# A change to a kernel

A Trainium2 kernel in raw Bass. Each change is traced through the code before it is run; then its result is given, and at the end why.

## The inputs

From the reference program:

~~~python
D_MODEL = 1024
BATCH = 1
SEQ = 512
DEPTH = 2
CHUNK = 64
Q_BLOCK = 128
RMS_EPS = 1e-6
ROPE_THETA = 500000.0
MLA_ROPE_THETA = 10000.0
MACARON_WEIGHT = 0.5
N_MOD = 9
D_FF = 2816
FOX_HEADS = 8
FOX_HD = 64
FOX_GATE_BIAS = 3.0
DSA_HEADS = 8
DSA_HD = 64
DSA_ROT = DSA_HD // 4
IDX_HEADS = 4
IDX_HD = 64
IDX_ROT = IDX_HD // 4
DSA_TOPK_MAX = 256
MLA_HEADS = 8
MLA_NOPE = 128
MLA_ROPE = 64
MLA_V = 128
MLA_Q_LORA = 384
MLA_KV_LORA = 256
MLA_DOWN = MLA_Q_LORA + MLA_KV_LORA + MLA_ROPE
HYB_SIZES = (FOX_HEADS * FOX_HD, FOX_HEADS * FOX_HD, FOX_HEADS * FOX_HD, FOX_HEADS,
             DSA_HEADS * DSA_HD, DSA_HEADS * DSA_HD, DSA_HEADS * DSA_HD,
             IDX_HEADS * IDX_HD, IDX_HEADS, IDX_HD)
HYB_IN = sum(HYB_SIZES)
HYB_OUT = FOX_HEADS * FOX_HD + DSA_HEADS * DSA_HD
N_EVEN = (DEPTH + 1) // 2
N_ODD = DEPTH // 2
D_FF_2 = 4 * D_MODEL
EPS = 1e-6
NEG_BIG = -1e30
M_HEADS = 4
M_DIM = D_MODEL // 16
M_WIDTH = M_HEADS * M_DIM
M_CONV = 4
M_CHUNK = 128
def setup_inputs(seed=0):
    out = dict(first_inputs(seed))
    for name, value in second_inputs(seed + 1).items():
        if name != "x":
            out[name + "_2"] = value
    return out
def setup_inputs(seed=0):
    import zlib
    import numpy as np
    out = dict(_drawn_inputs(seed))
    spreads = {}
    factors = {'norm_g': 5.083,
     'fox_b_f': 3.504,
     'mla_q_norm': 8.0,
     'mla_kv_norm': 8.0,
     'mlstm_norm_g_2': 8.0,
     'diff_q_norm_g_2': 7.515,
     'diff_k_norm_g_2': 7.57,
     'diff_subln_g_2': 4.37,
     'hgrn_lb_param_2': 3.283,
     'hgrn_norm_g_2': 8.0}
    for name, (base, spread) in spreads.items():
        noise = np.random.default_rng([zlib.crc32(name.encode()), seed]).standard_normal(out[name].shape)
        drawn = base * np.exp(spread * noise) if base else spread * noise
        out[name] = __import__('jax').numpy.asarray(drawn.astype(out[name].dtype))
    for name, factor in factors.items():
        out[name] = (out[name] * factor).astype(out[name].dtype)
    return out
~~~

## The kernel

This version passes the check below. Parts that the changes do not touch are left out, as marked.

~~~python
import math
from contextlib import ExitStack
import numpy as np
import concourse.bass as bass
from concourse import mybir
F32 = mybir.dt.float32
F32R = mybir.dt.float32r
I32 = mybir.dt.int32
U32 = mybir.dt.uint32
ALU = mybir.AluOpType
ACT = mybir.ActivationFunctionType
AX = mybir.AxisListType
# ... lines 13 to 18 left out
FC = FF // P
# ... lines 20 to 27 left out
FOX_H = 8
DSA_H = 8
# ... lines 30 to 32 left out
DUO_STEPS = (FOX_H + DSA_H) // 2 * 4
# ... lines 34 to 45 left out
def _offsets(table):
    off, n = {}, 0
    for name, width in table:
        off[name] = (n, width)
        n += width
# ... lines 51 to 58 left out
def slab_loop(eng, n, body, chains=(), unroll=RING, peel=None):
# ... lines 60 to 64 left out
    if turns >= 2:
        for ch, per in chains:
            ch.enter(per * unroll)
        with eng.Fori(0, turns) as it:
            for ch, _ in chains:
# ... lines 70 to 72 left out
        for ch, _ in chains:
# ... lines 74 to 95 left out
        self.cut = 0
# ... lines 97 to 125 left out
FQ, FK, DQ, DK, IQ, IK, GT, FV, DV = 0, 4, 8, 12, 16, 18, 19, 20, 24
# ... lines 127 to 130 left out
def build(nc, x, small, consts, consts2, pos, adab, w, out):
    with ExitStack() as ctx:
# ... lines 133 to 138 left out
        def sb(name, shape, dt=F32):
# ... lines 140 to 143 left out
        def over(name, shape, base, chunk=0):
# ... lines 145 to 147 left out
        big = sb("big", [P, 32, T])
        wk = sb("wk", [P, 6, T])
        tabs = sb("tabs", [P, 4, T])
        ring = sb("ring", [P, RING, SLAB])
        S = sb("S", [P, 2, T])
# ... lines 153 to 174 left out
        Z = nc.alloc_sbuf_tensor_at("Z", [P, 4, T], F32, offset=place["rt"])
        u_hi1 = over("u_hi1", [P, DC, T], "big", 28)
        u_hi2 = over("u_hi2", [P, DC, T], "wk")
        kv_high = over("kv_high", [P, 2, T], "wk", 4)
        cum_parts = over("cum_parts", [P, T], "sq")
        w_lo = over("w_lo", [P, RING, SLAB], "ring")
        w_hi = over("w_hi", [P, 2, SLAB], "S")
        big_r = over("big_r", [P, 32, T], "big")
        posi = big[:, 24, :].bitcast(I32)
        sqa = wk[:, 3, :]
        tmpf = tmp[:, :, :].rearrange("p a b -> p (a b)")
        cst2 = ada_in[:, :, :].rearrange("p a b -> p (a b)")
        gate_raw = cst2[:, NCONST2:NCONST2 + 64 * DEPTH].rearrange("p (l f c j) -> p l f c j", l=DEPTH, f=2, j=4)
        gate_flat = cst2[:, NCONST2:NCONST2 + 64 * DEPTH].rearrange("p (l i) -> p l i", l=DEPTH)
        gate_w = nc.alloc_sbuf_tensor_at("gate_w", [P, DEPTH, GATE_W], F32R, offset=place["ada_in"] + 4 * (NCONST2 + P))
        def gate_weights(l, c):
            return gate_w[:, l, 4 * c:4 * c + P]
        LP = [ctx.enter_context(nc.psum_tensor(f"LP{i}", [P, 2, T], F32)) for i in range(2)]
        XBS = ctx.enter_context(nc.psum_tensor("XB", [P, 4, T], F32))
        XB = [XBS[:, i, :] for i in range(4)]
        LPF = [t[:, :, :].rearrange("p a b -> p (a b)") for t in LP]
        sel40 = nc.alloc_sbuf_tensor_at("sel40", [P, T], F32R, offset=place["ada_in"] + 4 * (NCONST2 + T))
        selw = cst2[:, NCONST2 + 2 * T:NCONST2 + 2 * T + 32]
        seld = cst2[:, NCONST2 + 2 * T + 32:NCONST2 + 2 * T + 78]
        def half_sums(i, rows):
            return seld[:, 6 - 2 * i:6 - 2 * i + rows]
        def full_sums(i, rows):
            return selw[:, 21 - i:21 - i + rows]
        def halves_of(i):
            return sel40[0:40, i * P:(i + 1) * P]
        def qk_rows(i, r=slice(0, 40)):
            return big[r, 26 + i, :]
        def qk_parts(i, r=slice(0, 40)):
            return big_r[r, 29 - i, :]
        def mix_col(i, b=None, n=1):
            return ada_acc[:, 0:32] if b is None else ada_acc[:, 8 * b + i:8 * b + i + n]
        em_cols, mem_cols = ada_acc[:, 32:48], ada_acc[:, 48:64]
        def mem_col(cp, j, b):
            o = 4 * b + 2 * cp + j
            return mem_cols[:, o:o + 1]
        def memory_step(n):
            return n % 2, n // 2
        def gate_row(i):
            return big[0:4, (GI, GF)[i], :] if i < 2 else tmp[0:4, (i - 2) // 2, T * (i % 2):T * (i % 2) + T]
        def gate_rest(i):
            return big[32 * i:32 * i + 4, 27 + i, :]
        RQ, RKV = tabs[:, 0, :], tabs[:, 1, :]
        def latent_root(i, b=0, n=NB):
            return st[:, 16 + 4 * i + b:16 + 4 * i + b + n]
        def latent_high(c):
            return big_r[:, KN + c, :] if c < CKV else kv_high[:, c - CKV, :]
        def latent_squares(c):
            return Z[:, c, :] if c < 4 else tmpf[:, 1024:1536]
        AD = tmp[:, :, :].rearrange("p a (b t) -> p (a b) t", t=T)
        OD = [tabs[:, 0:3, :].rearrange("p a b -> p (a b)").rearrange("p (j t) -> p j t", j=2),
              wk[:, 0:3, :].rearrange("p a b -> p (a b)").rearrange("p (j t) -> p j t", j=2)]
        def cc(name, a=0, n=None):
            t, (o, wd) = (cst, COFF[name]) if name in COFF else (cst2, COFF2[name])
            return t[:, o + a:o + (wd if n is None else a + n)]
        rt4 = st[:, 54:58]
        R = tabs[:, 3, :]
        mean4, first4 = st[:, 0:4], st[:, 8:12]
        def square_home(c, late, second=False):
            if second:
                return tabs[:, 2 + c % 2, :] if c else rt[:, :]
            return sq[:, c % 2, :] if c else rstd[:, :] if late else sqa
        def square_bank(c):
            return XB[2 + c % 2][:, :] if 0 < c < DC - 2 else square_home(c, False)
        def root4(b=0, n=1):
            return st[:, 58 + b:58 + b + n]
        def cum_tile(hh):
            return big[:, IQ + hh - 4, :] if hh >= 4 else (rt[:, :], rstd[:, :], tabs[:, 0, :], tabs[:, 1, :])[hh]
        def hyb_row(i):
            return (sq[0:40, 0, :], sq[0:40, 1, :], rt[0:40, :])[i]
        gate_logs = XB[0][0:40, :]
        def idx_bank(n):
            return XB[3 * (n % 2)][:, 0:(n // IDX_H + 2) * P]
        masks = wk[:, 4, 0:2 * P]
        def key_gain(l):
            return st[:, 12 + l:13 + l]
# ... lines 255 to 261 stand in the diff
        def ones_row(rows, n=T):
            return cc("ones", 0, 1)[rows, :].to_broadcast([rows.stop - rows.start, n])
        def sp_(name, a=0, n=1):
            return sm[:, SOFF[name][0] + a:SOFF[name][0] + a + n]
        def blk(b):
            return slice(b * P, (b + 1) * P)
        def half(i):
            return slice(64 * (i % 2), 64 * (i % 2) + 64)
        def vals(c0, width):
            n = NB * width // T
            return big[:, c0:c0 + n, :].rearrange("p a b -> p (a b)").rearrange("p (t c) -> p t c", c=width)
        fv, dv = vals(FV, T), vals(DV, T)
        mv = [vals(MV + 2 * i, 256) for i in range(3)] + [tmpf[:, 0:1024].rearrange("p (t c) -> p t c", c=256)]
        xv, av, hv = vals(XV, 256), vals(AV, T), vals(HV, 256)
        def ffn_order(up, down, ada, more=0):
            return [(up + "a", FC // 2, DC * 256, ada, 1), (down + "a", DC, FC // 2 * P, more, 1),
                    (up + "b", FC // 2, DC * 256, ada, 1), (down + "b", DC, FC // 2 * P, 0, 1)]
        ORDER = ffn_order("gu00", "dn00", FC // 2, 2)
        ORDER += [("hyb", 10, DC * 256, 0, 1), ("hybv", 4, DC * 256, 0, 1), ("hybo", 4, DC * 256, 0, 1)]
        ORDER += ffn_order("gu01", "dn01", FC // 2) + ffn_order("gu10", "dn10", FC // 2)
        ORDER += [("mlad", 3, DC * 256, 0, 1), ("mlaq", 6, 3 * 256, 0, 1), ("mlak", 4, 2 * 256, 0, 1),
                  ("mlav", 4, 2 * 256, 0, 1), ("mlao", 4, DC * 256, 0, 1)]
        ORDER += ffn_order("gu11", "dn11", 0)
        for l in range(DEPTH):
            ORDER += [(f"in{l}", 10, DC * 256, 0, 1), (f"inv{l}", 4, DC * 256, 0, 1), (f"wo{l}", 4, DC * 256, 0, 1)]
            for part in "ab":
                ORDER += [(f"up{l}{part}", 8, DC * 256, 0, 1), (f"down{l}{part}", DC, 16 * P, 0, 1)]
        WIDTH = {name: (n, width, ada) for name, n, width, ada, _ in ORDER}
        CUT = {name for name, _, _, _, two in ORDER if two}
        CUT_SLABS, HIGH_HOME, slabs = [], [], 0
        HIGH_CHUNKS = {"hybo": (FK, FV), "mlao": (0, KN), "wo0": (AQ, AK, HQ, XQ), "wo1": (AQ, AK, HQ, XQ)}
        for name, n, width, _, two in ORDER:
            CUT_SLABS += [(slabs + k, width) for k in range(n if two else 0)]
            homes = HIGH_CHUNKS.get(name, ())
            HIGH_HOME += [(homes[k % len(homes)],) if homes else () for k in range(n if two else 0)]
# ... lines 297 to 302 stand in the diff
        def wo_cuts(q):
            return sum(BESIDE[0:q + 1])
        WO_N = WIDTH["hybo"][0]
        def normal_cuts(q):
            return q + 1 - wo_cuts(q)
        TURN = [sum(not home for home in HIGH_HOME[0:q]) % 2 for q in range(len(HIGH_HOME))]
        def home_before(q):
            same = [a for a in range(q) if HIGH_HOME[a] == HIGH_HOME[q] and (HIGH_HOME[q] or TURN[a] == TURN[q])]
            return CUT_SLABS[same[-1]][0] + 1 if same else 0
# ... lines 312 to 317 stand in the diff
            return w_hi[:, TURN[q], 0:width]
        def mixed_high(name, c):
            if name == "hybo":
                return big_r[:, FQ + c if c < 4 else DQ + c - 4, :]
            return big_r[:, QN + c if name == "mlao" else AV + c, :]
        def beside(pl, name):
            n, _, ada = WIDTH[name]
            return min(ada, N_ADA - (UP0 + 1) - pl.ada) if ada else 0
        def ada_batch(pl):
            first, end = pl.cols, UP0 + pl.ada + (UP0 + 1 + pl.ada == N_ADA)
            pl.cols = end
            return first, end - first
        def peeled(pl, name, n, n_ada):
            if name in SLAB_ORDER:
                return n
            return 4 if pl.slab == 0 or name in ("up0a", "up1a") else n_ada if 0 < n_ada < n else None
        SLAB_ORDER = {"hyb": HYB_ORDER, "in0": IN_ORDER, "in1": IN_ORDER}
        def ada_home(a):
            if a < FIRST:
                return big[:, 4 * a:4 * a + 4, :].rearrange("p a b -> p (a b)")
            return ada_in[:, a % 2, :]
        def first_ada(eng, a):
            if a < FIRST:
                eng.wait_ge(s(f"ada_first{a}"), 16)
            else:
                eng.wait_ge(s(f"ada_in{a % 2}"), 16)
            return ada_home(a)
        block = ctx.enter_context(nc.Block())
        @block.sync
        def _(sp):
            pl = Place(sp, s)
            def load_ada(a, it):
                if a < FIRST:
                    sp.dma_start(ada_home(a), w["ada"][a]).then_inc(s(f"ada_first{a}"), 16)
                    return
                if a >= FIRST + 2:
                    sp.wait_ge(s("ada_summed"), at(a - 1, it, RING))
                src = w["ada"][a] if isinstance(it, int) else w["ada"][it * RING + a]
                sp.dma_start(ada_in[:, a % 2, :], src).then_inc(s(f"ada_in{a % 2}"), 16)
            def load_first(slab):
                name, _, width, _, _ = ORDER[0]
                sp.dma_start(ring[:, slab, 0:width], w[name][slab]).then_inc(s(f"w_in{slab}"), 16)
            sp.dma_start(sm[:, :], small).then_inc(s("small_in"), 16)
            load_ada(0, 0)
            load_ada(1, 0)
            sp.dma_start(cst[:, 0:EARLY], consts[:, 0:EARLY]).then_inc(s("early_in"), 16)
            load_ada(2, 0)
            load_ada(3, 0)
            sp.dma_start(h[:, :, :], x).then_inc(s("x_in"), 16)
            load_ada(4, 0)
            load_ada(5, 0)
            load_ada(6, 0)
            load_first(0)
            load_ada(7, 0)
            sp.dma_start(modb[:, :], adab).then_inc(s("bias_in"), 16)
            load_first(1)
            sp.dma_start(posi, pos).then_inc(s("const_in"), 16)
            load_first(2)
            sp.dma_start(cst[:, EARLY:], consts[:, EARLY:]).then_inc(s("const_in"), 16)
            load_first(3)
            load_ada(UP0, 0)
            consts2_at = "gu11a"
            for name, n, width, _, _ in ORDER:
                n_ada = beside(pl, name)
                if name == consts2_at:
                    sp.wait_ge(s("ada_summed"), N_ADA)
                    sp.dma_start(cst2[:, 0:NCONST2], consts2).then_inc(s("const2_in"), 16)
                    for l in range(DEPTH):
                        cols = w[f"in{l}"][GATE_SLAB].rearrange("p (c f j) -> p c f j", f=2, j=P)
                        for i in range(2):
                            sp.dma_start(gate_raw[:, l, i, :, :], cols[:, :, i, 0:4]).then_inc(s("const2_in"), 16)
                def load(k, it):
                    slab = pl.slab + k
                    if slab >= RING:
                        sp.wait_ge(s("lin_done"), at(slab - RING + 1, it, RING))
                        src = w[name][SLAB_ORDER[name][k] if name in SLAB_ORDER else k] if isinstance(it, int) \
                            else w[name][it * RING + k]
                        sp.dma_start(ring[:, slab % RING, 0:width], src).then_inc(s(f"w_in{slab % RING}"), 16)
                    if k == 0 and pl.owed:
                        load_ada(UP0 + pl.ada, 0)
# ... lines 398 to 409 left out
        def _(pe):
# ... lines 411 to 419 left out
            def linear(name, kind, src, after=None, fresh=None, amid=None, between=None):
                n, width, _ = WIDTH[name]
# ... lines 422 to 428 left out
                def body(k, it):
# ... lines 430 to 433 left out
                    if cut:
# ... lines 435 to 438 left out
                        high, rest = w_high(pl.cut + k, width), w_lo[:, slot, 0:width]
                    else:
                        pe.wait_ge(s(f"w_in{slot}"), at(16 * (slab // RING + 1), it, 16))
                    r = ring[:, slot, 0:width]
# ... lines 443 to 446 left out
                    if kind == "down":
                        for c in range(width // P):
                            last = products(LP[p][:, 0, :], c, width // P, weights(blk(c)), src(c))
                    elif kind == "fm" and k == 0 and fresh is not None:
                        n_c = width // 256
# ... lines 452 to 469 left out
                    elif kind == "fm":
                        compact = name == "hyb" and k == 1
                        for c in range(width // 256):
                            for f, o in enumerate((64,) if compact else (0, P)):
                                last = products(LP[p][:, f, :], c, width // 256,
                                                weights(slice(c * 256 + o, c * 256 + o + P)), src(c))
                            if amid and c == width // 512 - 1:
                                amid(k)
                    else:
                        for b in range(NB):
                            for c in range(width // 256):
                                last = products(LPF[p][:, b * 256:(b + 1) * 256], c, width // 256,
# ... lines 482 to 496 left out
            def fill(n, bank=XB[3]):
                for _ in range(n):
# ... lines 499 to 553 left out
            def late_norm(twice=False, gates=None):
                fresh = Fresh(u_hi2, pl.ur, 2 if twice else 1, gates)
                pl.ur += DC
                return input_of(u_hi2), fresh
# ... lines 558 to 585 left out
            def diff_attention(l, val, beside):
                n_units = DIFF_H * NB
                p0, h0 = pl.prob, pl.head
                for n in range(n_units + 3):
# ... lines 590 to 596 left out
                    if 0 <= n - 2 < n_units:
# ... lines 598 to 601 left out
                        for b in range(qb + 1):
                            last = pe.transpose(XB[3][:, blk(b)], wk[:, 4 + i % 2, blk(b)], cc("ident"))
# ... lines 604 to 672 left out
            def fox_scores(g, qb, banks):
                W, d = (qb + 1) * P, slice(qb * P, (qb + 1) * P)
                for j in range(2):
                    mm(banks[j][:, 0:W], big[half(j), FQ + g, blk(qb)], big[half(j), FK + g, 0:W], stop=False)
# ... lines 677 to 736 left out
            linear("hybo", "fm", mixed("hybo"))
# ... lines 738 to 799 left out
            for l in range(DEPTH):
# ... lines 801 to 945 left out
                def weighted(n):
                    cp, b = memory_step(n)
                    pe.wait_ge(s("ms_ready"), u0 + n + 1)
                    sn = (S, ET)[n % 2]
# ... lines 950 to 980 left out
                for hh in range(3):
                    mix_sum(hh, wk[:, hh, :])
# ... lines 983 to 1047 left out
        def _(act):
# ... lines 1049 to 1051 left out
            def high(q, it=0):
                slab, width = CUT_SLABS[q]
# ... lines 1054 to 1057 left out
                f(used_part(q, w_high(q, width)), used_part(q, ring[:, slot, 0:width]), ACT.Copy).then_inc(s("w_high"), 1)
            def high_quarter(q, i):
                slab, width = CUT_SLABS[q]
                slot = slab % RING
                act.wait_ge(s(f"w_in{slot}"), 16 * (slab // RING + 1))
                f(quarter(w_high(q, width), i), quarter(ring[:, slot, :], i), ACT.Copy).then_inc(s("wo_high"), 1)
# ... lines 1064 to 1098 left out
            def late_chunk(c, gains, twice):
                f(u_hi2[:, c, :], h[:, c, :], ACT.Copy, scale=gains[:, c:c + 1]).then_inc(s("u_high"), 1)
# ... lines 1101 to 1181 left out
            def diff_attention(l, beside):
                n_units = DIFF_H * NB
                u0, p0 = 2 * l * n_units, pl.prob
                for n in range(n_units + 2):
                    if n < n_units:
# ... lines 1187 to 1191 left out
                        for m in range(2):
                            k = 2 * n + m
                            act.wait_ge(s("diff_max"), u0 + k + 1)
                            f(E[:, k % 4, 0:W], S[:, m, 0:W], ACT.Exp, scale=-1.0, bias=stat[:, k % 4, 0:1],
                              accum_out=stat[:, k % 4, 1:2]).then_inc(s("diff_exp"), 1)
                    if n >= 2:
                        i, W = n - 2, ((n - 2) % NB + 1) * P
                        act.wait_ge(s("transposed"), p0 + i + 1)
                        if i >= 2:
                            act.wait_ge(s("pv_done"), p0 + i - 1)
                        f(ET[:, i % 2, 0:W], XB[3][:, 0:W], ACT.Copy).then_inc(s("pt_done"), 1)
                    beside(n)
                pl.prob += n_units
            def duo_attention(pairs, beside=None, behind=None):
                n_steps = pairs * NB
                for n in range(n_steps + 2):
                    if n >= 2:
                        k, W = pl.duo + n - 2, ((n - 2) % NB + 1) * P
                        act.wait_ge(s("duo_transposed"), k + 1)
                        if k >= 2:
                            act.wait_ge(s("pv_duo"), k - 1)
                        pt = sq if k % 2 else ET
                        f(pt[:, :, 0:W], LP[1][:, :, 0:W], ACT.Copy).then_inc(s("duo_pt"), 1)
                    if n < n_steps:
                        k, W = pl.duo + n, (n % NB + 1) * P
                        for j in range(2):
                            e = 2 * (k % 2) + j
                            act.wait_ge(s("duo_max"), 2 * k + j + 1)
                            f(E[:, e, 0:W], duo_masked(k)[:, j, 0:W], ACT.Exp, scale=-1.0, bias=stat[:, e, 0:1],
                              accum_out=stat[:, e, 1:2]).then_inc(s("duo_exp"), 1)
                        if beside:
                            beside(n)
                    if behind:
                        behind(n)
                pl.duo += n_steps
            act.wait_ge(s("small_in"), 16)
            f(csil[:, :], sp_("cond", 0, DC), ACT.Silu).then_inc(s("cond_ready"), 1)
            act.wait_ge(s("early_in"), 16)
            act.wait_ge(s("x_in"), 16)
            ffn(0, 0, "gu00", "dn00")
            hrms()
            high(pl.cut + 1)
            high_input(u_hi1, (3 * 1) * DC)
            high(pl.cut + 2)
            def index_relus(first):
                for n in range(first, first + 2):
                    act.wait_ge(s("idx_done"), n + 1)
                    f(idx_bank(n), idx_bank(n), ACT.Relu, scale=0.125).then_inc(s("idx_relu"), 1)
            def hyb_take(k):
                g, c = pl.group + k, 2 * HYB_ORDER[k]
                act.wait_ge(s("lin_done"), pl.slab + k + 1)
                if c == IK:
                    o = LP[g % 2][:, 0, :]
                    f(sp_("foxb")[32:40, :], sp_("foxb")[0:8, :], ACT.Copy)
                    f(big[0:32, GT, :], o[64:96, :], ACT.Copy)
                    f(big[32:40, GT, :], o[64:72, :], ACT.Copy)
                    f(big[64:68, GT, :], o[96:100, :], ACT.Copy)
                    f(big[0:64, IK, :], o[0:64, :], ACT.Copy)
                    f(big[64:128, IK, :], o[0:64, :], ACT.Copy).then_inc(s(f"lin_taken{g % 2}"), 1)
                    return
                f(big[:, c:c + 2, :], LP[g % 2][:, :, :], ACT.Copy, scale=-0.125 if c in (FK, FK + 2, DK, DK + 2) else 1.0)\
                    .then_inc(s(f"lin_taken{g % 2}"), 1)
            def gates_and_index(k, it):
                if k == 9:
                    take_gates(0, [XB[1], XB[2]])
                if k >= 4:
                    index_relus(2 * (k - 4))
                hyb_take(k)
                if k == 2:
                    pl.got("gate_abs")
                    f(hyb_row(2), hyb_row(2), ACT.Exp, scale=-1.0).then_inc(s("scalar_chain"), 1)
                    pl.got("scalar_chain")
                    f(gate_logs, hyb_row(2), ACT.Ln, bias=1.0).then_inc(s("gate_ln"), 1)
            def take_gates(first, banks):
                for i, bank in enumerate(banks):
                    act.wait_ge(s("cum_spread"), first + i + 1)
                    f(cum_tile(first + i), bank[:, :], ACT.Copy).then_inc(s("cum_taken"), 1)
            def values_beside(k, it):
                if k < 3:
                    take_gates(2 + 2 * k, [XB[1], XB[2]])
            layer("hyb", gates_and_index)
            layer("hybv", values_beside, last=True)
            def cut_output(name, c):
                pl.got("o_taken")
                high_mixed(name, c)
# ... lines 1277 to 1286 stand in the diff
            layer("hybo", last=True)
            ffn(0, 2, "gu01", "dn01", 2)
            ffn(1, 0, "gu10", "dn10")
            hrms()
            high(pl.cut + 1)
            high_input(u_hi1, (N_MOD + 3 * 1) * DC)
            first = pl.group
            def latent_square(k, it):
                act.wait_ge(s("lin_done"), pl.slab + k + 1)
                if k < 2:
                    o, n = Z[:, 2 * k:2 * k + 2, :], 2
                else:
                    o, n = latent_squares(4).unsqueeze(1), 1
                f(o, LP[(first + k) % 2][:, 0:n, :], ACT.Square).then_inc(s("latent_squared"), 1)
            def round_latents(k):
                act.wait_ge(s(f"lin_taken{(first + k) % 2}"), (first + k) // 2 + 1)
                for c in ((0, 1), (2, 3), (4,))[k]:
                    f(latent_high(c), big[:, c, :], ACT.Copy).then_inc(s("latent_high"), 1)
            def latent_roots(k, it):
                if k < 2:
                    pl.got("latent_summed")
                    f(latent_root(k), XB[3][:, 4 * k:4 * k + NB], ACT.Sqrt, scale=1.0 / (384, 256)[k], bias=cc("eps"))\
                        .then_inc(s("latent_root"), 1)
                if k == 0:
                    round_latents(2)
            layer("mlad", latent_square, behind=lambda k: round_latents(k) if k < 2 else None)
            layer("mlaq", latent_roots)
            layer("mlak")
            layer("mlav", last=True)
            def beside_heads(n):
                if n in (7, 8, 11, 12, 15, 16):
                    cut_output("mlao", (7, 8, 11, 12, 15, 16).index(n))
                if n in (1, 2, 5, 6):
                    high_quarter(pl.cut, (1, 2, 5, 6).index(n))
                if n in (9, 10, 13, 14):
                    high_quarter(pl.cut + 1, (9, 10, 13, 14).index(n))
            duo_attention(MLA_H // 2, None, beside_heads)
            cut_output("mlao", 6)
            cut_output("mlao", 7)
            layer("mlao", last=True)
            ffn(1, 2, "gu11", "dn11", 2)
            for l in range(DEPTH):
                late_rms(sp_("norm1", l * DC, DC) if l else gain, cut_at=(7,) if l else (6,), twice=l == 0)
                first = pl.group - 1
                def slab_taken(k):
                    g = first + k
                    act.wait_ge(s(f"lin_taken{g % 2}"), g // 2 + 1)
                def squares_of(k, it):
                    k += 1
                    if 1 <= k < 5:
                        act.wait_ge(s("lin_done"), pl.slab + k)
                        c = 22 + 2 * ((k - 1) % 2)
                        f(big[:, c:c + 2, :], LP[(first + k) % 2][:, :, :], ACT.Square).then_inc(s("qk_squared"), 1)
                        c = AQ + 2 * k - 2
                        gains = sp_("qn", l) if k < 3 else key_gain(l)
                        f(big[:, c:c + 2, :], LP[(first + k) % 2][:, :, :], ACT.Copy, scale=gains)\
                            .then_inc(s(f"lin_taken{(first + k) % 2}"), 1)
                    if k == 1:
                        f(gate_rest(0), XB[2][64:68, :], ACT.Copy)
                        f(gate_rest(1), XB[2][96:100, :], ACT.Copy).then_inc(s("gates_moved"), 1)
                def qk_root(i):
                    pl.got("qk_means")
                    f(qk_rows(i), qk_rows(i), ACT.Sqrt, scale=1.0 / P, bias=cc("eps")[0:40, :])\
                        .then_inc(s("qk_root"), 1)
                def level_exp(step):
                    pl.got("x_ready")
                    z = Z[:, 2 * (step % 2):2 * (step % 2) + 2, :]
                    f(z, z, ACT.Exp).then_inc(s("ex_ready"), 1)
                def conv_silu(c):
                    pl.got("conv_raw")
                    f(big[:, XQ + c, :], big[:, 24 + c % 2, :], ACT.Silu).then_inc(s("conv_silu"), 1)
                def in_place(c, fn):
                    return f(big[:, c:c + 2, :], big[:, c:c + 2, :], fn)
                def behind_slab(k):
                    if k == 2:
                        qk_root(0)
                    if k == 4:
                        pl.got("gate_abs")
                        f(gate_row(4), gate_row(4), ACT.Exp, scale=-1.0).then_inc(s("scalar_chain"), 1)
                        pl.got("scalar_chain")
# ... lines 1367 to 1411 left out
                def beside_maps(n):
                    if n == 9:
                        pl.got("h_mix")
                        f(tabs[:, 0:2, :], u[:, 6:8, :], ACT.Square).then_inc(s("mix_squared"), 1)
                        square_head(0, wk[:, 0, :])
# ... lines 1417 to 1419 left out
                    if n == 13:
                        square_head(1, wk[:, 1, :])
                    if n == 16:
                        square_head(2, wk[:, 2, :])
# ... lines 1424 to 1429 left out
                high_quarter(pl.cut, 0)
                for n in range(2, 2 * NB):
                    memory_exp(n)
                    high_quarter(pl.cut + (n - 1) // 4, (n - 1) % 4)
# ... lines 1434 to 1439 left out
                high_quarter(pl.cut + 1, 3)
# ... lines 1441 to 1468 left out
        def _(gp):
            pl = Place(gp, s)
            def rest(q, it=0):
                slab, width = CUT_SLABS[q]
                gp.wait_ge(s("w_high"), at(normal_cuts(q), it, RING))
                gp.tensor_tensor(used_part(q, w_lo[:, slab % RING, 0:width]), used_part(q, ring[:, slab % RING, 0:width]),
                                 used_part(q, w_high(q, width)).bitcast(F32), ALU.subtract).then_inc(s("w_cut"), 1)
# ... lines 1476 to 1563 left out
            def turn(chunks, t, home=S):
# ... lines 1565 to 1586 left out
            layer("hybo", last=True)
# ... lines 1588 to 1595 left out
            def key_turn(k):
                if k == 2:
                    turn((KR,), tabs[:, 3, :], wk[:, 2:4, :])
            def query_turns(k):
                if k % 2 == 0:
                    turn((QR + k, QR + k + 1), tabs[:, 3, :], wk[:, 2:4, :])
# ... lines 1602 to 1639 left out
        def _(dve):
# ... lines 1641 to 1705 left out
            def quarter_rest(q, i):
                slab, width = CUT_SLABS[q]
                pl.got("wo_high")
                ins = tt(quarter(w_lo[:, slab % RING, :], i), quarter(ring[:, slab % RING, :], i),
                         quarter(w_high(q, width), i).bitcast(F32), ALU.subtract)
                if i == 3:
                    ins.then_inc(s("wo_cut"), 1)
# ... lines 1713 to 1747 left out
            def late_input(gains, twice=False):
                norm_passed(DC - 3 if pl.wo else DC - 2)
                pl.wo = False
                for c in range(DC):
                    pl.got("u_high")
                    stt(u_lo[:, c, :], h[:, c, :], gains[:, c:c + 1], u_hi2[:, c, :].bitcast(F32), ALU.mult, ALU.subtract)\
# ... lines 1754 to 1917 left out
            def map_minimum(l, k):
# ... lines 1919 to 1922 left out
                dve.tensor_tensor_reduce(
                    out=S[:, k % 2, 0:W], in0=XB[k % 3][:, 0:W], in1=cc("causal", T - W, W), scale=1.0,
                    scalar=-LOWEST, op0=ALU.add, op1=ALU.min, accum_out=stat[:, k % 4, 0:1])\
                    .then_inc(s("diff_max"), 1)
            def diff_attention(l, dst, lam, beside):
# ... lines 1928 to 1932 left out
                for n in range(n_units + 3):
# ... lines 1934 to 1936 left out
                    if 1 <= n <= n_units:
# ... lines 1938 to 1941 left out
                        link(ts(wk[:, 3, 0:W], E[:, e + 1, 0:W], stat[:, e + 1, 3:4], lam, ALU.mult, ALU.mult))
                        if i >= 2:
                            dve.wait_ge(s("transposed"), p0 + i - 1)
                        stt(wk[:, 4 + i % 2, 0:W], E[:, e, 0:W], stat[:, e, 3:4], wk[:, 3, 0:W],
# ... lines 1946 to 2010 left out
                pl.got("gate_ln")
                link(tt(gate_logs, hyb_row(1), gate_logs, ALU.subtract))
                link(dve.tensor_tensor_scan(hyb_row(1), ones_row(slice(0, 40)), gate_logs, 0.0, ALU.mult, ALU.add))
                low = slice(32, 40)
                link(ts(cum_parts[0:40, :], hyb_row(1), 1.0, None, ALU.mult))
                tt(cum_parts[low, :], sq[low, 1, :], cum_parts[low, :].bitcast(F32), ALU.subtract)\
                    .then_inc(s("cum_ready"), 1)
            def index_sums(first):
                for n in range(first, first + 2):
                    qb, i = n // IDX_H + 1, n % IDX_H
                    sc = select_tile(qb)
                    dve.wait_ge(s("idx_relu"), n + 1)
                    iwc = tokw[:, 4 * qb + i:4 * qb + i + 1]
                    before = sc if i else cc("chunk", T - (qb + 1) * P, (qb + 1) * P)
                    stt(sc, idx_bank(n), iwc, before, ALU.mult, ALU.add).then_inc(s("idx_used"), 1)
                    dve.wait_ge(s("idx_used"), n + 1)
            def select(r):
                qb, i = 1 + r // (TOPK // 8), r % (TOPK // 8)
                W, sc = (qb + 1) * P, select_tile(qb)
                work, eq = tmpf[:, 1152:1152 + W], wk[:, 5, 0:W] if qb == 3 else tmpf[:, 1664:1664 + W]
                src = work if i else sc
                link(dve.max(st[:, 0:8], src))
                if i < TOPK // 8 - 1:
                    link(dve.match_replace(work, st[:, 0:8], src, LOWEST))
                    return
                thr = st[:, 7:8]
                link(ts(work, sc, thr, 0.0, ALU.is_gt, ALU.add, accum_out=st[:, 8:9]))
                link(ts(st[:, 9:10], st[:, 8:9], -1.0, float(TOPK), ALU.mult, ALU.add))
                link(ts(eq, sc, thr, None, ALU.is_equal))
                link(dve.tensor_tensor_scan(sc, ones_row(slice(0, P), W), eq, 0.0, ALU.mult, ALU.add))
                link(stt(sc, sc, st[:, 9:10], eq, ALU.is_le, ALU.mult))
                link(tt(sc, sc, work, ALU.add))
                link(ts(sc, sc, NEG, -NEG, ALU.mult, ALU.add))
            def turn_hyb(k):
                g = pl.group + k
                dve.wait_ge(s(f"lin_taken{g % 2}"), g // 2 + 1)
                for c in HYB_TURN[k]:
                    r = pl.rope
                    sines = XB[1 + r % 2][:, :]
                    link(dve.stream_shuffle(sines, big[:, c, :], TURNED))
                    link(tt(sines, tabs[:, 0, :], sines, ALU.mult))
                    dve.wait_ge(s("rope_cos"), r + 1)
                    tt(big[:, c, :], sines, big[:, 22 + r % 2, :], ALU.add).then_inc(s("rope_done"), 1)
                    pl.rope += 1
                dve.wait_ge(s("rope_done"), pl.rope)
            def hyb_taken(k, it, p):
                if k == 1:
                    gates_high()
                if k < len(HYB_TURN):
                    turn_hyb(k)
                if k == 2:
                    pl.got("iw_raw")
                    ts(tokw[:, :], XB[3][:, 0:16], 0.5, None, ALU.mult).then_inc(s("iw_taken"), 1)
                    pl.got("iw_taken")
                    gates_sum()
                if 3 <= k < 9:
                    index_sums(2 * (k - 3))
                for r in {4: range(0, 6), 5: range(6, 12), 6: range(12, 18), 7: range(18, 26), 8: range(26, 31),
                          9: range(31, 38)}.get(k, ()):
                    select(r)
            value_tokens = tokens([fv[:, :, 0:256], fv[:, :, 256:512], dv[:, :, 0:256], dv[:, :, 256:512]])
            def hybv_taken(k, it, p):
                value_tokens(k, it, p)
                for r in (range(38, 44), range(44, 48), (), ())[k]:
                    select(r)
            take("hyb", hyb_taken)
            link(ts(masks[:, P:2 * P], cc("causal", T - P, P), -1.0, None, ALU.mult))
            link(ts(masks[:, 0:P], cc("chunk", T - P, P), -1.0, None, ALU.mult))
            dve.nop().then_inc(s("masks_ready"), 1)
            take("hybv", hybv_taken)
            def chunked(qb, W):
                return cc("chunk", T - W, W)
            def gate_tile(hh, qb, W):
                if qb == 0:
                    dve.wait_ge(s("cum_taken"), hh + 1)
                return cum_tile(hh)[:, 0:W]
            def duo_bias(hh, qb, W):
                if hh < FOX_H:
                    return gate_tile(hh, qb, W)
                return select_tile(qb) if qb else masks[:, 0:P]
# ... lines 2091 to 2100 stand in the diff
            residual(0, 1, "hybo")
            ffn(0, 2, "gu01", "dn01")
            ffn(1, 0, "gu10", "dn10")
            mod_in(1, 1)
            def latents(k, it, p):
                pl.got("latent_squared")
                for i, (c, g) in enumerate((((0, sp_("q_norm", 0)), (1, sp_("q_norm", 1))),
                                            ((2, sp_("q_norm", 2)), (3, sp_("kv_norm", 0))),
                                            ((4, sp_("kv_norm", 1)), (KR, -MLA_SCALE)))[k]):
                    ins = ts(big[:, c, :], LP[p][:, i, :], g, None, ALU.mult)
                ins.then_inc(s(f"lin_taken{p}"), 1)
            def latent_recip(i):
                pl.got("latent_root")
                dve.reciprocal(latent_root(i), latent_root(i)).then_inc(s("latent_recip"), 1)
            def latent_copy(i, tile):
                pl.got("latent_spread")
                ts(tile, XB[0][:, :], -MLA_SCALE if i else 1.0, None, ALU.mult).then_inc(s("latent_copied"), 1)
                pl.got("latent_copied")
            def scaled(dst0, tile):
                def body(k, it, p):
                    tt(big[:, dst0 + 2 * k:dst0 + 2 * k + 2, :], LP[p][:, :, :],
                       tile.unsqueeze(1).to_broadcast([P, 2, T]), ALU.mult).then_inc(s(f"lin_taken{p}"), 1)
                return body
            queries, keys = scaled(QN, RQ), scaled(KN, RKV)
            def queries_taken(k, it, p):
                if k == 0:
                    latent_recip(0)
                    latent_copy(0, RQ)
                queries(k, it, p)
                if k == 0:
                    latent_recip(1)
                if k == 2:
                    turn((KR,), tabs[:, 2, :], wk[:, 2:4, :])
                if k == 2:
                    latent_copy(1, RKV)
            def keys_taken(k, it, p):
                keys(k, it, p)
                if k % 2 == 0:
                    turn((QR + k, QR + k + 1), tabs[:, 2, :], wk[:, 2:4, :])
            def values_taken(k, it, p):
                tt(mv[k], LPF[p].rearrange("p (t c) -> p t c", c=256),
                   latent_root(1).unsqueeze(2).to_broadcast([P, NB, 256]), ALU.mult).then_inc(s(f"lin_taken{p}"), 1)
            link(ts(cc("chunk"), cc("chunk"), -1.0, None, ALU.mult))
            take("mlad", latents)
            take("mlaq", queries_taken)
            take("mlak", keys_taken)
            take("mlav", values_taken)
            def rests_beside_heads(n):
                if n in (8, 9, 12, 13, 16, 17):
                    rest_mixed("mlao", (8, 9, 12, 13, 16, 17).index(n))
                for q, units in enumerate(((2, 3, 6, 7), (10, 11, 14, 15))):
                    if n in units:
                        quarter_rest(pl.cut + q, units.index(n))
            duo_attention(MLA_H // 2, lambda hh, qb, W: chunked(qb, W), 0, beside=rests_beside_heads, wide=True)
            rest_mixed("mlao", 6)
            rest_mixed("mlao", 7)
            residual(1, 1, "mlao")
            ffn(1, 2, "gu11", "dn11")
            for l in range(DEPTH):
                init = 0.8 - 0.6 * math.exp(-0.3 * l)
                late_input(sp_("norm1", l * DC, DC) if l else gain, twice=l == 0)
                r4 = slice(0, 4)
                def gates_scaled():
                    pl.got("gates_moved")
                    for i in range(2):
                        rows = slice(32 * i, 32 * i + 4)
                        o = XB[2][rows, :]
                        link(tt(o, o, gate_rest(i), ALU.add))
                        tt(gate_row(i), o, R[rows, :], ALU.mult).then_inc(s("gates_scaled"), 1)
                    pl.got("gates_scaled", 2)
                def gates_begin():
                    link(ts(gate_row(3), gate_row(1), sp_("gateb", 2 * l + 1)[r4, :], None, ALU.add))
                    link(ts(gate_row(2), gate_row(3), 0.0, None, ALU.min))
                    stt(gate_row(4), gate_row(3), -1.0, gate_row(3), ALU.mult, ALU.max).then_inc(s("gate_abs"), 1)
                    link(ts(gate_row(0), gate_row(0), sp_("gateb", 2 * l)[r4, :], None, ALU.add))
                def gates_end():
                    pl.got("gate_ln")
                    link(tt(gate_row(3), gate_row(2), gate_row(4), ALU.subtract))
                    link(dve.tensor_tensor_scan(gate_row(2), ones_row(r4), gate_row(3), 0.0, ALU.mult, ALU.add))
                    link(tt(gate_row(3), gate_row(0), gate_row(2), ALU.subtract))
# ... lines 2181 to 2347 left out
                def memory_weights(n):
# ... lines 2349 to 2353 left out
                    stt((S, ET)[n % 2][:, :, 0:W], LP[(n + 1) % 2][:, :, 0:W], 0.125, E[:, 2 * (n % 2):2 * (n % 2) + 2, 0:W],
# ... lines 2355 to 2379 left out
                for n in range(1, 2 * NB + 1):
# ... lines 2381 to 2384 left out
                    quarter_rest(pl.cut + (n - 1) // 4, (n - 1) % 4)
# ... lines 2386 to 2496 left out
def kernel(**inp):
# ... lines 2498 to 2535 left out
    W["hybo"] = _fm(a["hyb_w_out"][0])
# ... lines 2537 to 2566 left out
        return nc.dram_tensor(name, arr.shape, mybir.dt.from_np(arr.dtype), kind="ExternalInput").ap()
# ... lines 2568 to 2575 left out
~~~

## The check

Each version is built for the chip and then run in the instruction-level simulator with its race detector on. The run must end, and the outputs must be finite and agree with the reference within bounds. A version can fail by a data race, a semaphore race, a deadlock, NaN or inf, wrong values, a read of memory that it has not written, or a refusal by the build. The simulator fills memory that was never written with NaN and refuses most reads of bytes that still belong to an earlier tile.

## Change 1, to the kernel above

~~~diff
--- before.py
+++ after.py
@@ -255,7 +255,7 @@
         turn_sign = st[:, 14:15]
         TURNED = [8, 9, 10, 11, 12, 13, 14, 15, 0, 1, 2, 3, 4, 5, 6, 7] + list(range(16, 32))
         def duo_masked(k):
-            return S if k % 2 == 0 else big[:, 28:30, :] if k < DUO_STEPS else wk[:, 0:2, :]
+            return S if k % 2 == 0 else big[:, 28:30, :] if k < DUO_STEPS else big[:, FK:FK + 2, :]
         def select_tile(qb):
             o = (0, 256, 640)[qb - 1]
             return tmpf[:, o:o + (qb + 1) * P]
@@ -297,6 +297,8 @@
             slabs += n
         COMPACT = [name for name, n, _, _, two in ORDER for _ in range(n if two else 0)].index("hyb") + 1
         HIGH_HOME[COMPACT + 1] = (FQ,)
+        FIRST_OUT = [name for name, n, _, _, two in ORDER for _ in range(n if two else 0)].index("hybo")
+        HIGH_HOME[FIRST_OUT] = ("wk",)
         def used_part(q, t):
             return t.rearrange("p (c f) -> p c f", f=256)[:, :, 64:192] if q == COMPACT else t
         BESIDE = [name in HIGH_CHUNKS and k < 2 for name, n, _, _, two in ORDER for k in range(n if two else 0)]
@@ -312,6 +314,8 @@
         def quarter(t, i):
             return t[:, i * T:(i + 1) * T]
         def w_high(q, width):
+            if q == FIRST_OUT:
+                return u_hi2[:, 0:4, :].rearrange("p a b -> p (a b)")[:, 0:width]
             if HIGH_HOME[q]:
                 c = HIGH_HOME[q][0]
                 return big_r[:, c:c + 4, :].rearrange("p a b -> p (a b)")[:, 0:width]
@@ -1277,10 +1281,10 @@
             def behind_heads(n):
                 if n % NB == 3 and n >= 7 and n < 32:
                     cut_output("hybo", n // NB - 1)
-                if n in (20, 21, 22, 24):
-                    high_quarter(pl.cut, (20, 21, 22, 24).index(n))
-                if n in (25, 26, 28, 29):
-                    high_quarter(pl.cut + 1, (25, 26, 28, 29).index(n))
+                if n in (5, 8, 9, 12):
+                    high_quarter(pl.cut, (5, 8, 9, 12).index(n))
+                if n in (20, 24, 25, 28):
+                    high_quarter(pl.cut + 1, (20, 24, 25, 28).index(n))
             duo_attention((FOX_H + DSA_H) // 2, None,
                           behind_heads)
             cut_output("hybo", 7)
@@ -2091,10 +2095,10 @@
             def beside_heads(n):
                 if n in (16, 17, 18, 21, 25, 29):
                     rest_mixed("hybo", (16, 17, 18, 21, 25, 29).index(n))
-                if n in (22, 23, 24, 26):
-                    quarter_rest(pl.cut, (22, 23, 24, 26).index(n))
-                if n in (27, 28, 30, 31):
-                    quarter_rest(pl.cut + 1, (27, 28, 30, 31).index(n))
+                if n in (8, 9, 12, 13):
+                    quarter_rest(pl.cut, (8, 9, 12, 13).index(n))
+                if n in (22, 26, 27, 30):
+                    quarter_rest(pl.cut + 1, (22, 26, 27, 30).index(n))
             duo_attention((FOX_H + DSA_H) // 2, duo_bias, 0, beside=beside_heads)
             rest_mixed("hybo", 6)
             rest_mixed("hybo", 7)
~~~

### Trace

1. The diff, in order.
 - `duo_masked`: the third branch, odd `k` at or above `DUO_STEPS`, moves from `wk[:, 0:2, :]` to `big[:, FK:FK + 2, :]`. FK is 4, so this is chunks 4 and 5 of `big`.
 - `FIRST_OUT` names the first hybo cut slab, and its `HIGH_HOME` becomes `("wk",)`.
 - `w_high` returns `u_hi2[:, 0:4, :]`, which is `wk` chunks 0 to 3, for that slab.
 - ACT `behind_heads`: first-slab quarters at n = 5, 8, 9, 12 and second-slab quarters at 20, 24, 25, 28 (semaphore `wo_high`).
 - DVE `beside_heads`: quarters at 8, 9, 12, 13 and at 22, 26, 27, 30 (semaphores `wo_high`, `wo_cut`).

2. When does the third branch run? `DUO_STEPS = (8 + 8) // 2 * 4` = 32. The hyb attention runs 8 pairs × 4 = 32 steps, k = 0..31, then `pl.duo += n_steps`. The MLA attention, `duo_attention(MLA_H // 2, ...)`, runs k = 32..47. So only MLA's odd steps k = 33, 35, ..., 47 use the new place. ACT reads it as `duo_masked(k)[:, j, 0:W]`, so j = 0 lies in chunk 4 and j = 1 in chunk 5. The DVE's masked-minimum write is not printed, but `duo_max` gates that read, and MLA's masked scores have to be written there.

3. Who else uses chunks 4 and 5 of `big` during MLA? The constants QN, KN, QR, KR and MV are not printed, so the space is counted.
 - Queries: `dst0 + 2 * k` over 6 slabs from QN is 12 chunks. They hold QN (8) and the four rotary chunks that `turn((QR + k, QR + k + 1), ...)` works on.
 - Keys: 4 slabs from KN, 8 chunks.
 - KR: 1 chunk, written by `latents` and turned in place.
 - Values: `vals(MV + 2 * i, 256)` for three i, 2 chunks each, 6 in all. The fourth value tile is in `tmpf`.
 That is 27 live chunks of 32 when attention starts.

4. The other five: `HIGH_CHUNKS["mlao"] = (0, KN)`, so mlao slab 0's high part fills chunks 0 to 3. ACT writes them at MLA n = 1, 2, 5, 6. Chunks 0 and 1 must therefore be dead almost at the start. If 2 and 3 are dead too, only one chunk is left, and chunks 4 and 5 cannot both be free.

5. Could a live block sit at 2 or 3 and leave 4 and 5 free?
 - A block of 12 or 8 chunks beginning at 2 or 3 runs over 4 and 5.
 - The 6-chunk value block beginning at 2 or 3 also runs over them.
 - KR at 2 or 3 would be overwritten at n = 5 or 6 by `high_quarter`, although every pair of heads needs the shared rotary key. The passing version excludes that.
 So at least one of chunks 4 and 5 is live in every layout. The natural one is that `latents` fills 0, 1, 2, 3, 4 and then KR, so KR = 5, QN = 6, KN = 18, MV = 26, ending exactly at 32. That layout is inferred, but the collision does not depend on it.

6. First MLA trips, with KR in chunk 5. Step n = 0 (k = 32) uses `S`. Step n = 1 (k = 33, W = 256) writes masked scores to chunk 4, columns 0:256, and for head j = 1 to chunk 5, columns 0:256. Steps n = 2 and 3 still need the rotary key for columns 0:384 and 0:512, and so do the later pairs' steps 4 to 15. At n = 3 (k = 35, W = 512) the whole of chunk 5 is replaced. At the last step n = 15 (k = 47) it is replaced again. Nothing between these writes restores KR.

7. If the live chunk is instead values or keys, later score or value products read it likewise. If it is a query, `mixed_high("mlao", c)` returns `big_r[QN + c]`. The mixed outputs placed there from n = 7 would then be overwritten by later odd steps before mlao reads them. No layout saves it.

8. Is the collision ordered? The DVE's write for k = 33 follows the PE's scores of step 33, since it consumes them. The PE's score products for step 34 read KR from SBUF. The two masked places alternate by `k % 2`, which indicates scores of neighbouring steps in flight together. A PE wait made for step 34's PSUM bank protects that bank and need not cover step 33's write to chunk 5. The PE's MLA score lines and their waits are left out, so the exact wait is unseen. In a two-deep pipeline, scores of step 34 need only step 32's minimum, and the DVE write of step 33 runs beside the PE read. The engines synchronise only through semaphores, as the Trainium skill's architecture page says, so those accesses would be a data race. If some unseen wait did serialise them, KR would be finite but wrong.

9. Remaining hunks: does the earlier first slab hit live `wk`? Chunks 0 to 3 are taken; `masks` is chunk 4 and `eq` chunk 5, so both are outside. The DVE's hyb attention body is left out, so any temporary of its own in `wk` cannot be judged. The printed `sqa` is chunk 3; its use for hybo's residual belongs after slab 0's product.

10. Ring and quarters: `high_quarter` waits for `w_in` of its slot, which closes the read of `ring`. Does the DVE meet a `wo_high` that ACT has not reached? Pairs are 5→8, 8→9, 9→12, 12→13, then 20→22, 24→26, 25→27, 28→30. The smallest gap is one step, which MLA also uses (1→2, 2→3). ACT's step 8 needs `duo_max` of step 8, which the DVE issues before its step 9 work, so no cycle appears.

11. Second slab home FV (chunks 20 to 23) at n = 20: fox pairs end at step 15. ACT at n = 20 has k = 18 for its transposed copy and has waited `pv_duo` ≥ 17, so steps 0 to 16 are done and `fv` is dead. The slab at hybo k = 2 keeps home FK. Its `home_before` no longer finds hybo slab 0, but fox keys are dead by then and `hybo` inputs sit in FQ and DQ, so it is closed.

12. Weighing: the hybo moves mostly close. The certain fault is that MLA's odd masked scores land on a live chunk of `big`, most likely the rotary key. The race detector should meet it first, at k = 33 against the PE's next score read. Finite wrong values are the alternative if unseen waits order the two. The forecast is a data race.

Verdict before the run: it fails with a data race (chance of passing: 6 in 100).

### Result

The version failed with a data race.

~~~text
RaceCondition: Single-core race (core 0)
WRITE(big_51) without proper synchronization with prior op READ(big_51) which is PE instruction #6828, but this WRITE is only synchronized with PE instructions through #6825.
Prior Instruction I-7613 :  PE Matmult out=[dt.float32@XB_set:[[2048, 128], [1, 384]]] in=[dt.float32@big_51_set+2560:[[16384, 64], [1, 384]], dt.float32@big_51_set+7424:[[16384, 64], [1, 128]]] start_tensor_calc=False stop_tensor_calc=True tile_size=(64, 128) tile_position=(0, 0)  update:S[duo_scores]++1
Current Instruction I-22992 : DVE TENSOR_TENSOR_REDUCE_ADD_MIN wait:S[duo_exp]>=64 out=[dt.float32@big_51_set+2560:[[16384, 128], [1, 256]], dt.float32@stat_71_set+12:[[16, 128], [1, 1]]] in=[dt.float32@XB_set+1536:[[2048, 128], [1, 256]], dt.float32@cst_60_set+1411:[[1923, 128], [1, 256]], 300000000000000000000000000000000000000, 1] isa_opcode=174 verify=True op_name=TENSOR_TENSOR_REDUCE_ADD_MIN rd1_en=True subdim=0 shape=CustomDveShape.TTSS imm2=0.0 row=1 perf_max=0 stateful=False 
~~~

## Trying a fix

Steps 6 and 8 found it. Offset 2560 is 5 × 512, chunk 5 of `big`, at `k` = 33, `j` = 1: the DVE writes 256 columns over the key PE #6828 read 384 wide. `duo_masked` needs a place dead throughout MLA; `wk[:, 0:2, :]` is the one already proved.

~~~diff
--- before.py
+++ after.py
@@ -256,5 +256,5 @@
         TURNED = [8, 9, 10, 11, 12, 13, 14, 15, 0, 1, 2, 3, 4, 5, 6, 7] + list(range(16, 32))
         def duo_masked(k):
-            return S if k % 2 == 0 else big[:, 28:30, :] if k < DUO_STEPS else big[:, FK:FK + 2, :]
+            return S if k % 2 == 0 else big[:, 28:30, :] if k < DUO_STEPS else wk[:, 0:2, :]
         def select_tile(qb):
             o = (0, 256, 640)[qb - 1]
~~~

Odd MLA steps leave the live key, and `wk` chunks 0 and 1 were free there in the passing version. The first hybo slab's high part in `wk` is read by the hybo product before step 32, so both uses fit. The failing run reached MLA without an earlier race, which speaks for the moved quarters. What remains is a wrong value, or a late fault in left-out lines; neither looks likely. Chance of passing: 90 in 100.

The patched version passed the check.

The run confirms that the masked scores of the odd MLA steps can use `wk[:, 0:2, :]` again, and that the two hybo slabs' moved quarters pass together with it in the simulator; the patched version was not run on a chip. The patch cures the fault and adds no wait. It gives up one line of the change, the new MLA place. No hunk was tested alone.

## Why change 1 failed

The deciding rule comes from the code: a masked-score place for odd MLA steps may only be one whose contents no later step still reads. Before the change `wk[:, 0:2, :]` protected these lines, since the rotary key is not in `wk`.

A chip would be harmed: engines are ordered only by semaphores, as the Trainium skill's architecture page says, and even an ordered write destroys a chunk that later pairs read.

The trace in hindsight. The forecast of a data race was right. Steps 3 to 6 decided it and hold: 27 live chunks plus four for mlao's first slab leave one free of 32, while the new place needs two.

Step 5's layout was inferred. The message supports KR = 5 and QR = 14, hence QN = 6; KN = 18 and MV = 26 stay unconfirmed. Step 8's overlap rested on left-out PE waits, and the result settles it. Step 9's account of `wk` and step 10's place for the DVE's quarter work rested on left-out lines; the patched version, which keeps those hunks, passed in the simulator.

To carry over. When a scratch place moves onto part of a shared buffer, count the chunks live in the phase that uses the branch, not the phase that named the chunk. Then look for a later step that still reads them.
